# A change to a kernel

A Trainium2 kernel in Tile. Each change is traced through the code before it is run; then its result is given, and at the end why.

## The inputs

From the reference program:

~~~python
D_MODEL = 2048
BATCH = 1
SEQ = 512
DEPTH = 1
POOL_WIDTH = D_MODEL // 2
POOL_WINDOWS = (2, 4, 8, 16)
POOL_GROUPS = len(POOL_WINDOWS)
POOL_GROUP_DIM = POOL_WIDTH // POOL_GROUPS
SB_HEAD_DIM = 128
SB_HEADS = (D_MODEL // 2) // SB_HEAD_DIM
SB_WIDTH = SB_HEADS * SB_HEAD_DIM
N_BRANCHES = 2
IN_WIDTH = POOL_WIDTH + 3 * SB_WIDTH + N_BRANCHES * D_MODEL
D_FF = 4 * D_MODEL
Q_BLOCK = 128
N_MOD = 6
EPS = 1e-6
kernel_name = "hybrid_pool_stickbreak_gated_block"
_drawn_inputs = setup_inputs
def setup_inputs(seed: int = 0) -> dict:
    key = jax.random.key(seed)
    ks = jax.random.split(key, 20)
    f32 = jnp.float32
    L = DEPTH
    def nrm(k, shape, fan_in, gain=1.0):
        return jax.random.normal(k, shape, f32) * (gain * fan_in ** -0.5)
    return {
        "x": jax.random.normal(ks[0], (BATCH, SEQ, D_MODEL), f32),
        "c": jax.random.normal(ks[1], (BATCH, D_MODEL), f32),
        "w_ada": nrm(ks[2], (L, D_MODEL, N_MOD * D_MODEL), D_MODEL, 0.5),
        "b_ada": 0.02 * jax.random.normal(ks[3], (L, N_MOD * D_MODEL), f32),
        "norm1_w": 1.0 + 0.05 * jax.random.normal(ks[4], (L, D_MODEL), f32),
        "w_in": nrm(ks[5], (L, D_MODEL, IN_WIDTH), D_MODEL),
        "q_norm_w": 1.0 + 0.05 * jax.random.normal(ks[6], (L, SB_HEAD_DIM), f32),
        "k_norm_w": 1.0 + 0.05 * jax.random.normal(ks[7], (L, SB_HEAD_DIM), f32),
        "w_pool": nrm(ks[8], (L, POOL_GROUPS, POOL_GROUP_DIM, POOL_GROUP_DIM), POOL_GROUP_DIM),
        "pool_scale": 1.0 + 0.1 * jax.random.normal(ks[9], (L, POOL_WIDTH), f32),
        "w_a_up": nrm(ks[10], (L, POOL_WIDTH, D_MODEL), POOL_WIDTH),
        "w_b_up": nrm(ks[11], (L, SB_WIDTH, D_MODEL), SB_WIDTH),
        "w_o": nrm(ks[12], (L, D_MODEL, D_MODEL), D_MODEL),
        "norm2_w": 1.0 + 0.05 * jax.random.normal(ks[13], (L, D_MODEL), f32),
        "w_ff1": nrm(ks[14], (L, D_MODEL, D_FF), D_MODEL),
        "w_ff2": nrm(ks[15], (L, D_FF, D_MODEL), D_FF),
    }
def setup_inputs(seed=0):
    import zlib
    import numpy as np
    out = dict(_drawn_inputs(seed))
    spreads = {}
    factors = {'norm1_w': 5.35, 'q_norm_w': 8.0, 'k_norm_w': 8.0, 'pool_scale': 3.803, 'norm2_w': 8.0}
    for name, (base, spread) in spreads.items():
        noise = np.random.default_rng([zlib.crc32(name.encode()), seed]).standard_normal(out[name].shape)
        drawn = base * np.exp(spread * noise) if base else spread * noise
        out[name] = __import__('jax').numpy.asarray(drawn.astype(out[name].dtype))
    for name, factor in factors.items():
        out[name] = (out[name] * factor).astype(out[name].dtype)
    return out
~~~

## The kernel

This version passes the check below.

~~~python
import math
from collections import deque
from contextlib import ExitStack
import concourse.bass as bass
import concourse.tile as tile
from concourse import mybir
from concourse.masks import make_identity
from concourse._compat import with_exitstack
F32 = mybir.dt.float32
F32R = mybir.dt.float32r
AF = mybir.ActivationFunctionType
ALU = mybir.AluOpType
PSUM = bass.MemoryType.PSUM
P = 128
T = 512
D = 2048
KT = D // P
NT = T // P
NH = 8
HD = 128
EPS = 1e-6
WINDOWS = (2, 4, 8, 16)
Q0, K0, V0, GA0, GB0 = 1024, 2048, 3072, 4096, 6144
SLOTS = 66
RAW = 4
SPLIT = 5
STAGGER = 9
BLOCKS = (1, 1, 2, 2, 2, 4, 4)
def f(ap):
    return ap.bitcast(F32)
class Item:
    def __init__(self, go, load=None, prep=None, takes=False, frees=False, ticks=0):
        self.go, self.load, self.prep, self.takes, self.frees, self.ticks = go, load, prep, takes, frees, ticks
def spread(main, side, upto=1.0):
    out, n = [], max(1, int(len(main) * upto))
    done = 0
    for i, m in enumerate(main):
        out.append(m)
        want = min(len(side), -(-len(side) * (i + 1) // n))
        out += side[done:want]
        done = want
    return out + side[done:]
def pin_order(tc):
    last = {}
    for ins in list(tc.nc.cur_bb.bb.instructions):
        if type(ins).__name__.startswith("Bass"):
            continue
        if ins.engine in last:
            tc.add_manual_dep(ins, last[ins.engine].name,
                              mybir.DependencyInfo(mybir.DependencyClass.NoSync, mybir.DependencyReason.DATA),
                              reason="program order")
        last[ins.engine] = ins
@with_exitstack
def block_kernel(ctx: ExitStack, tc: tile.TileContext, x, c, w_ada, b_ada, norm1_w, w_in, q_norm_w,
                 k_norm_w, w_pool, pool_scale, w_a_up, w_b_up, w_o, norm2_w, w_ff1, w_ff2, out):
    nc = tc.nc
    x, out = x[0], out[0]
    w_ada, b_ada, w_in, w_pool, w_a_up, w_b_up, w_o, w_ff1, w_ff2 = (
        a[0] for a in (w_ada, b_ada, w_in, w_pool, w_a_up, w_b_up, w_o, w_ff1, w_ff2))
    const = ctx.enter_context(tc.tile_pool(name="const", bufs=1))
    wp = ctx.enter_context(tc.tile_pool(name="wp", bufs=RAW))
    sl = ctx.enter_context(tc.tile_pool(name="sl", bufs=SLOTS))
    acc = ctx.enter_context(tc.tile_pool(name="acc", bufs=4, space=PSUM))
    misc = ctx.enter_context(tc.tile_pool(name="misc", bufs=1, space=PSUM))
    count = [0]
    def name_of(name):
        count[0] += 1
        return f"{name}_{count[0]}"
    def slot(dtype=F32, name="t"):
        return sl.tile([P, T], dtype, tag="slot", name=name_of(name))
    turn = [0]
    def accum():
        turn[0] += 1
        more = phase["banks"]
        if turn[0] % (4 + more) < 4:
            return acc.tile([P, T], F32, tag="acc", name=name_of("ps"))
        return ps_pool().tile([P, T], F32, tag="more", name=name_of("ps"))
    def misc_ps():
        return misc.tile([P, T], F32, tag="misc", name=name_of("pm"))
    def split_into(src, hi, lo, scale=None):
        if scale is None:
            nc.scalar.activation(hi, src, AF.Copy)
            nc.vector.tensor_tensor(lo, src, f(hi), op=ALU.subtract)
        else:
            nc.scalar.activation(hi, src, AF.Copy, scale=scale)
            nc.vector.scalar_tensor_tensor(lo, src, scale, f(hi), op0=ALU.mult, op1=ALU.subtract)
    def split(src, name="s", scale=None):
        hi, lo = slot(F32R, name + "h"), slot(F32R, name + "l")
        split_into(src, hi, lo, scale)
        return hi, lo
    def newton(v, r, t):
        nc.vector.tensor_tensor(t, r, r, op=ALU.mult)
        nc.vector.tensor_tensor(t, t, v, op=ALU.mult)
        nc.vector.tensor_scalar(t, t, -0.5, 1.5, op0=ALU.mult, op1=ALU.add)
        nc.vector.tensor_tensor(r, r, t, op=ALU.mult)
    def rsqrt_table(v, r):
        nc.scalar.activation(r, v, AF.Ln)
        nc.scalar.activation(r, r, AF.Exp, scale=-0.5)
    ident = const.tile([P, P], F32, name="ident")
    make_identity(nc, ident)
    ones = const.tile([P, P], F32, name="ones")
    nc.gpsimd.memset(ones, 1.0)
    ones_r = const.tile([P, P], F32R, name="ones_r")
    nc.vector.tensor_copy(ones_r, ones)
    tri_f = const.tile([P, P], F32, name="tri_f")
    nc.gpsimd.affine_select(out=tri_f, in_=ones, pattern=[[-1, P]], compare_op=ALU.is_gt, fill=0.0,
                            base=0, channel_multiplier=1)
    tri = const.tile([P, P], F32R, name="tri")
    nc.vector.tensor_copy(tri, tri_f)
    rcount = const.tile([P, 16], F32, name="rcount")
    for i in range(16):
        nc.gpsimd.memset(rcount[:, i:i + 1], 1.0 / (i + 1))
    phase = {"sb": None, "ps": None, "banks": 0}
    def open_pools(sb=None, ps=None, banks=0):
        phase["banks"], turn[0] = banks, 0
        for kind, args in (("sb", sb), ("ps", ps)):
            if phase[kind] is not None:
                phase[kind][0].close()
                phase[kind] = None
            if args is not None:
                name, bufs = args
                stack = ExitStack()
                kw = {} if kind == "sb" else {"space": PSUM}
                phase[kind] = (stack, stack.enter_context(tc.tile_pool(name=name, bufs=bufs, **kw)))
    def sb_pool():
        return phase["sb"][1]
    def ps_pool():
        return phase["ps"][1]
    open_pools(("xp", 1), ("st", 3))
    def start_ps():
        return ps_pool().tile([P, T], F32, tag="st", name=name_of("st"))
    va = sb_pool().tile([P, P], F32, name="va")
    vb = sb_pool().tile([P, P], F32, name="vb")
    rows = lambda v: v.rearrange("(a p) -> a p", p=P)
    nc.scalar.dma_start(vb[0:16, :], rows(c[0]))
    nc.scalar.dma_start(vb[16:17, :], q_norm_w)
    nc.scalar.dma_start(vb[17:18, :], k_norm_w)
    nc.scalar.dma_start(vb[18:26, :], rows(pool_scale[0]))
    nc.scalar.dma_start(va[0:96, :], rows(b_ada))
    nc.scalar.dma_start(va[96:112, :], rows(norm1_w[0]))
    nc.scalar.dma_start(va[112:128, :], rows(norm2_w[0]))
    xs = []
    for t in range(NT):
        xs.append(sb_pool().tile([P, D], F32, name=f"x{t}"))
        nc.sync.dma_start(xs[t], x[t * P:(t + 1) * P, :])
    vaT = const.tile([P, P], F32, name="vaT")
    vbT = const.tile([P, 26], F32, name="vbT")
    pv = misc_ps()
    nc.tensor.transpose(pv[:, 0:26], vb[0:26, :], ident[0:26, 0:26])
    nc.vector.tensor_copy(vbT, pv[:, 0:26])
    pv = misc_ps()
    nc.tensor.transpose(pv[:, 0:P], va, ident)
    nc.vector.tensor_copy(vaT, pv[:, 0:P])
    baT, n1T, n2T = vaT[:, 0:96], vaT[:, 96:112], vaT[:, 112:128]
    psT = vbT[:, 18:26]
    sc = const.tile([P, KT], F32, name="sc")
    nc.scalar.activation(sc, vbT[:, 0:16], AF.Sigmoid)
    nc.vector.tensor_tensor(sc, sc, vbT[:, 0:16], op=ALU.mult)
    scz = const.tile([P, KT, 32], F32, name="scz")
    nc.gpsimd.memset(scz, 0.0)
    nc.vector.tensor_copy(scz[:, :, 0:1], sc.rearrange("p (k o) -> p k o", o=1))
    wqk = const.tile([P, 1], F32, name="wqk")
    nc.vector.scalar_tensor_tensor(wqk, vbT[:, 16:17], 1.0 / math.sqrt(HD), vbT[:, 17:18],
                                   op0=ALU.mult, op1=ALU.mult)
    a1, sh1, a2, sh2 = (const.tile([P, KT], F32, name=n) for n in ("a1", "sh1", "a2", "sh2"))
    def rms_rows(ssq, name):
        rv, rr, rt = (const.tile([P, NT], F32, name=name + n) for n in "vrt")
        nc.vector.tensor_reduce(rv, ssq, axis=mybir.AxisListType.X, op=ALU.add)
        nc.vector.tensor_scalar(rv, rv, 1.0 / D, EPS, op0=ALU.mult, op1=ALU.add)
        rsqrt_table(rv, rr)
        newton(rv, rr, rt)
        diag = slot(name="diag")
        for t in range(NT):
            nc.vector.tensor_scalar(diag[:, t * P:(t + 1) * P], ident, rr[:, t:t + 1], None, op0=ALU.mult)
        pr = misc_ps()
        nc.tensor.matmul(pr, lhsT=ones, rhs=diag, start=True, stop=True)
        rb = slot(name="rb")
        nc.vector.tensor_copy(rb, pr)
        return rb
    def raw_tile():
        return wp.tile([P, 2 * T], F32, tag="raw", name=name_of("raw"))
    def load_raw(w, k0, nk, c0, width):
        raw = raw_tile()
        r = w[k0 * P:(k0 + nk) * P, :]
        view = raw[:, 0:nk * width].rearrange("p (a n) -> p a n", n=width)
        runs = (c0,) if isinstance(c0, int) else c0
        n = width // len(runs)
        for i, cc in enumerate(runs):
            nc.sync.dma_start(view[:, :, i * n:(i + 1) * n], r[:, cc:cc + n].rearrange("(a p) n -> p a n", p=P))
        return raw
    def split_tiles():
        return (wp.tile([P, T], F32R, tag="whi", name=name_of("whi"), bufs=SPLIT),
                wp.tile([P, T], F32R, tag="wlo", name=name_of("wlo"), bufs=SPLIT))
    def products(ps, lh, ll, rh, rl, start, stop):
        nc.tensor.matmul(ps, lhsT=lh, rhs=rh, start=start, stop=False)
        nc.tensor.matmul(ps, lhsT=lh, rhs=rl, start=False, stop=False)
        nc.tensor.matmul(ps, lhsT=ll, rhs=rh, start=False, stop=stop)
    def group(w, c0, act, evac, k_lo, k_hi, w_k0=0, token_major=False, ticks=1):
        ps, items = [None] * 4, []
        for k0 in range(k_lo, k_hi, 2):
            nk, cell = min(2, k_hi - k0), {}
            def load(k0=k0, nk=nk, cell=cell):
                cell["raw"] = load_raw(w, w_k0 + k0, nk, c0, T)
            for kk in range(nk):
                def prep(kk=kk, cell=cell):
                    cell[kk] = split_tiles()
                    split_into(cell["raw"][:, kk * T:(kk + 1) * T], *cell[kk])
                def go(k=k0 + kk, kk=kk, cell=cell):
                    wh, wl = cell[kk]
                    ah, al = act[k]
                    for i in range(4):
                        if k == k_lo:
                            ps[i] = accum()
                        cols = slice(i * P, (i + 1) * P)
                        if token_major:
                            products(ps[i], ah[:, cols], al[:, cols], wh, wl, k == k_lo, k == k_hi - 1)
                        else:
                            products(ps[i], wh[:, cols], wl[:, cols], ah, al, k == k_lo, k == k_hi - 1)
                        if k == k_hi - 1:
                            evac(i, ps[i])
                items.append(Item(go, load if kk == 0 else None, prep, kk == 0, kk == nk - 1, ticks))
        return items
    def do(fn, *args):
        return Item(lambda: fn(*args))
    def ada(section, k0, nk, finish, on_pe=False, extra=None):
        width = nk * P
        col0 = section * D + k0 * P
        per = min(KT, 2 * T // width)
        st, items = {}, []
        for c0 in range(0, KT, per):
            cell = {}
            def load(c0=c0, cell=cell):
                cell["raw"] = load_raw(w_ada, c0, per, col0, width)
            def go(c0=c0, cell=cell):
                if not st:
                    st["sum"] = start_ps() if on_pe else slot(name="ada")
                s = st["sum"]
                for kk in range(per):
                    k = c0 + kk
                    raw = cell["raw"][:, kk * width:(kk + 1) * width]
                    if on_pe:
                        j = k % 4
                        nc.tensor.matmul(s[32 * j:32 * (j + 1), 0:width], lhsT=scz[:, k, :], rhs=raw,
                                         start=k < 4, stop=k >= KT - 4, tile_position=(0, 32 * j),
                                         skip_group_check=True)
                    elif k == 0:
                        nc.vector.tensor_scalar(s[:, 0:width], raw, sc[:, 0:1], None, op0=ALU.mult)
                    else:
                        nc.vector.scalar_tensor_tensor(s[:, 0:width], raw, sc[:, k:k + 1], s[:, 0:width],
                                                       op0=ALU.mult, op1=ALU.add)
            if on_pe:
                items.append(Item(go, load, takes=True, frees=True))
            else:
                items.append(Item(None, load, go, takes=True, frees=True))
        def end():
            s = st["sum"]
            if on_pe:
                part = slot(name="ada")
                nc.scalar.activation(part[:, 0:width], s[:, 0:width], AF.Copy)
                s = part
            finish(s)
        items.append(Item(end, extra) if on_pe else Item(None, extra, end))
        return items
    def ada_columns(section, k0, nk, dest, norm=None, on_pe=False):
        def finish(s):
            pr = misc_ps()
            for j in range(nk):
                nc.tensor.matmul(pr[:, j:j + 1], lhsT=s[:, j * P:(j + 1) * P], rhs=ones[:, 0:1],
                                 start=True, stop=True)
            bias = baT[:, section * KT + k0:section * KT + k0 + nk]
            o = dest[:, k0:k0 + nk]
            if norm is None:
                nc.vector.tensor_tensor(o, pr[:, 0:nk], bias, op=ALU.add)
            else:
                nc.vector.scalar_tensor_tensor(o, pr[:, 0:nk], 1.0, bias, op0=ALU.add, op1=ALU.add)
                nc.vector.tensor_tensor(o, o, norm[:, k0:k0 + nk], op=ALU.mult)
        return ada(section, k0, nk, finish, on_pe)
    def ada_rows(section, kb, dest):
        col0, cell = section * D + kb * T, {}
        def load():
            cell["b"] = slot(name="brow")
            nc.sync.dma_start(cell["b"][0:1, :], b_ada[col0:col0 + T].rearrange("(o n) -> o n", o=1))
        def finish(s):
            nc.vector.tensor_tensor(s[0:1, :], s[0:1, :], cell["b"][0:1, :], op=ALU.add)
            sh, sl_ = split(s, "adr")
            pr = misc_ps()
            nc.tensor.matmul(pr, lhsT=ones_r, rhs=sh, start=True, stop=False)
            nc.tensor.matmul(pr, lhsT=ones_r, rhs=sl_, start=False, stop=True)
            dest[kb] = slot(name="gate")
            nc.scalar.activation(dest[kb], pr, AF.Copy)
        return ada(section, 4 * kb, 4, finish, extra=load)
    side, waiting = [], deque()
    clock = {"now": 0, "next": 0}
    def tick():
        clock["now"] += 1
        if waiting and clock["now"] >= clock["next"] and waiting[0][0]():
            _, makers, gap = waiting.popleft()
            side.extend(m() for m in makers)
            clock["next"] = clock["now"] + gap
        for g in list(side):
            try:
                next(g)
            except StopIteration:
                side.remove(g)
    def drain():
        while side or waiting:
            tick()
    def each(fn, args):
        def steps():
            for a in args:
                fn(a)
                yield
        return steps()
    h = [None] * KT
    xT = [slot(name="xT") for _ in range(KT)]
    ssq = const.tile([P, NT, 4], F32, name="ssq")
    for half in range(2):
        ts = (2 * half, 2 * half + 1)
        cols = slice(half * 256, half * 256 + 256)
        for t in ts:
            for j in range(4):
                nc.scalar.activation(slot(name="junk"), xs[t][:, j * T:(j + 1) * T], AF.Square,
                                     accum_out=ssq[:, t, j:j + 1])
        for k in range(0, KT, 2):
            pt = start_ps()
            for kk in range(2):
                for i, t in enumerate(ts):
                    o = kk * 256 + i * P
                    nc.tensor.transpose(pt[:, o:o + P], xs[t][:, (k + kk) * P:(k + kk + 1) * P], ident)
            nc.scalar.activation(xT[k][:, cols], pt[:, 0:256], AF.Copy)
            nc.vector.tensor_copy(xT[k + 1][:, cols], pt[:, 256:512])
    rb1 = rms_rows(ssq, "n1")
    def make_h(k):
        nc.vector.scalar_tensor_tensor(xT[k], xT[k], a1[:, k:k + 1], rb1, op0=ALU.mult, op1=ALU.mult)
        hh, hl = slot(F32R, "hh"), slot(F32R, "hl")
        nc.scalar.activation(hh, xT[k], AF.Identity, bias=sh1[:, k:k + 1])
        nc.vector.scalar_tensor_tensor(hl, xT[k], sh1[:, k:k + 1], f(hh), op0=ALU.add, op1=ALU.subtract)
        h[k] = (hh, hl)
    first = {n: [None] * 4 for n in ("qk0", "v0", "qk1", "v1")}
    plan = ((("qk0"), (Q0, K0), False), ("v0", V0, True), ("qk1", (Q0 + 256, K0 + 256), False),
            ("v1", V0 + 512, True))
    def add_up(tiles, begin):
        def evac(i, ps):
            if begin:
                tiles[i] = slot(name="sum")
                nc.scalar.activation(tiles[i], ps, AF.Copy)
            else:
                nc.vector.tensor_tensor(tiles[i], ps, tiles[i], op=ALU.add)
        return evac
    stream = []
    starts = [sum(BLOCKS[:b]) for b in range(len(BLOCKS))]
    def ada_block(b):
        k0, nk = starts[b], BLOCKS[b]
        return (ada_columns(1, k0, nk, a1, n1T, on_pe=True)
                + ada_columns(0, k0, nk, sh1, on_pe=nk < 4)
                + [do(make_h, k) for k in range(k0, k0 + nk)])
    stream += ada_block(0)
    for b, (k0, nk) in enumerate(zip(starts, BLOCKS)):
        main = []
        for n, cols, tm in plan:
            main += group(w_in, cols, h, add_up(first[n], b == 0), k0, k0 + nk, token_major=tm, ticks=0)
        stream += spread(main, ada_block(b + 1), 0.8) if b + 1 < len(BLOCKS) else main
    OFF = (0, 512, 1024, 896)
    W5 = 1280
    qk = {}
    vraw, vs = {}, {}
    kq = {}
    attn, attn_s = [None] * NH, [None] * NH
    def put(store, key):
        store[key] = [None] * 4
        def evac(i, ps):
            store[key][i] = slot(name="pr")
            nc.scalar.activation(store[key][i], ps, AF.Copy)
        return evac
    def split_v(g):
        vs[g] = [None] * NT
        def one(i):
            vs[g][i] = split(vraw[g][i], "v")
        return each(one, range(NT))
    def keys(p):
        st = kq[p] = {"k": [None, None]}
        kv, rk, kt = (const.tile([P, 8], F32, name=f"{n}{p}") for n in ("kv", "rk", "kt"))
        for i in range(2):
            sq = slot(name="ksq")
            nc.scalar.activation(sq, qk[p][2 + i], AF.Square)
            yield
            pk = misc_ps()
            for s in range(NT):
                nc.tensor.matmul(pk[:, s:s + 1], lhsT=sq[:, s * P:(s + 1) * P], rhs=ones[:, 0:1],
                                 start=True, stop=True)
            st["k"][i] = split(qk[p][2 + i], "k")
            yield
            nc.vector.tensor_scalar(kv[:, 4 * i:4 * i + 4], pk[:, 0:4], 1.0 / HD, EPS, op0=ALU.mult, op1=ALU.add)
        rsqrt_table(kv, rk)
        newton(kv, rk, kt)
        st["rk"] = rk
        yield
    def wide(dtype=F32, name="w"):
        return sb_pool().tile([P, W5], dtype, tag="at", name=name_of(name))
    def zps(name):
        return ps_pool().tile([P, 1536], F32, tag="z", name=name_of(name))
    def before_query(t):
        for s in range(NT):
            d = t[:, OFF[s]:OFF[s] + P]
            nc.gpsimd.affine_select(out=d, in_=d, pattern=[[1, P]], compare_op=ALU.is_gt, fill=0.0,
                                    base=0, channel_multiplier=-1)
    def head(p, i):
        hd = 2 * p + i
        g, hc = hd // 4, (hd % 4) * P
        span = [slice(OFF[s], OFF[s] + T - s * P) for s in range(NT)]
        q = qk[p][i]
        sq = slot(name="sq")
        nc.scalar.activation(sq, q, AF.Square)
        yield
        sqh, sql = split(sq, "sq")
        yield
        pq = misc_ps()
        nc.tensor.matmul(pq, lhsT=ones_r, rhs=sqh, start=True, stop=False)
        nc.tensor.matmul(pq, lhsT=ones_r, rhs=sql, start=False, stop=True)
        yield
        v, r = slot(name="qv"), slot(name="qr")
        nc.vector.tensor_scalar(v, pq, 1.0 / HD, EPS, op0=ALU.mult, op1=ALU.add)
        rsqrt_table(v, r)
        yield
        newton(v, r, sq)
        nc.vector.scalar_tensor_tensor(r, q, wqk, r, op0=ALU.mult, op1=ALU.mult)
        yield
        qh, ql = split(r, "qn")
        yield
        kh, kl = kq[p]["k"][i]
        z = zps("z")
        for s in range(NT):
            ks, ts = slice(s * P, (s + 1) * P), slice(s * P, T)
            products(z[:, span[s]], kh[:, ks], kl[:, ks], qh[:, ts], ql[:, ts], True, True)
        yield
        zs = wide(name="zs")
        for s in range(NT):
            nc.scalar.activation(zs[:, span[s]], z[:, span[s]], AF.Copy,
                                 scale=kq[p]["rk"][:, 4 * i + s:4 * i + s + 1])
        yield
        t1 = wide(name="t1")
        nc.scalar.activation(t1, zs, AF.Abs)
        yield
        nc.scalar.activation(t1, t1, AF.Exp, scale=-1.0)
        yield
        nc.scalar.activation(t1, t1, AF.Ln, bias=1.0)
        yield
        nl = wide(name="nl")
        nc.vector.scalar_tensor_tensor(nl, zs, 0.0, t1, op0=ALU.max, op1=ALU.add)
        nc.vector.scalar_tensor_tensor(zs, zs, 0.0, t1, op0=ALU.min, op1=ALU.subtract)
        before_query(nl)
        yield
        nh, nlo = wide(F32R, "nh"), wide(F32R, "nlo")
        split_into(nl, nh, nlo)
        yield
        suf = zps("suf")
        for s in range(NT):
            o = suf[:, span[s]]
            for j in range(s, NT):
                lhs, oo = tri if j == s else ones_r, o[:, (j - s) * P:]
                nc.tensor.matmul(oo, lhsT=lhs, rhs=nh[:, span[j]], start=j == s, stop=False)
                nc.tensor.matmul(oo, lhsT=lhs, rhs=nlo[:, span[j]], start=False, stop=j == NT - 1)
        yield
        nc.vector.tensor_tensor(zs, zs, suf[:, 0:W5], op=ALU.subtract)
        yield
        nc.scalar.activation(zs, zs, AF.Exp)
        before_query(zs)
        yield
        ah, al = wide(F32R, "ah"), wide(F32R, "al")
        split_into(zs, ah, al)
        yield
        po = misc_ps()
        for s in range(NT):
            vh, vl = vs[g][s]
            products(po[:, s * P:], vh[:, hc:hc + P], vl[:, hc:hc + P], ah[:, span[s]], al[:, span[s]],
                     s == 0, s == NT - 1)
        yield
        attn[hd] = slot(name="attn")
        nc.scalar.activation(attn[hd], po, AF.Copy)
        yield
    def after_start():
        open_pools(("at", 5), ("zps", 1))
        qk[0], qk[1], vraw[0], vraw[1] = (first[n] for n in ("qk0", "qk1", "v0", "v1"))
        for hd in range(NH):
            p, i = hd // 2, hd % 2
            makers = [lambda p=p, i=i: head(p, i)]
            if i == 0:
                makers.insert(0, lambda p=p: keys(p))
            if hd % 4 == 0:
                makers.insert(0, lambda g=hd // 4: split_v(g))
            waiting.append((lambda p=p: p in qk and qk[p][3] is not None, makers, STAGGER))
    stream.append(do(after_start))
    us, pieces = {}, [None] * 8
    yp = [None] * 8
    def pool_steps(g2):
        for i in range(4):
            u, w = us[g2][i], WINDOWS[2 * g2 + i // 2]
            cur, step = u, 1
            while step < w:
                nxt = slot(name="us")
                nc.vector.tensor_copy(nxt[:, 0:step], cur[:, 0:step])
                nc.vector.tensor_tensor(nxt[:, step:], cur[:, step:], cur[:, 0:T - step], op=ALU.add)
                cur, step = nxt, 2 * step
                if step in (4, 16):
                    yield
            pd = slot(name="pd")
            nc.vector.tensor_tensor(pd[:, 0:w - 1], cur[:, 0:w - 1], rcount[:, 0:w - 1], op=ALU.mult)
            nc.vector.tensor_tensor(pd[:, 0:w - 1], pd[:, 0:w - 1], u[:, 0:w - 1], op=ALU.subtract)
            nc.vector.scalar_tensor_tensor(pd[:, w - 1:], cur[:, w - 1:], 1.0 / w, u[:, w - 1:],
                                           op0=ALU.mult, op1=ALU.subtract)
            pieces[4 * g2 + i] = split(pd, "pd")
            yield
    def mix(g):
        cell = {}
        def load():
            cell["raw"] = load_raw(w_pool[g], 0, 2, 0, 256)
        def prep():
            cell["w"] = split_tiles()
            split_into(cell["raw"][:, 0:T], *cell["w"])
        def go():
            wh, wl = cell["w"]
            for e in range(2):
                pm = accum()
                for ci in range(2):
                    cols = slice(ci * 256 + e * P, ci * 256 + (e + 1) * P)
                    products(pm, wh[:, cols], wl[:, cols], *pieces[2 * g + ci], ci == 0, ci == 1)
                yp[2 * g + e] = split(pm, "yp", psT[:, 2 * g + e:2 * g + e + 1])
        return [Item(go, load, prep, True, True)]
    sig = {}
    def put_sig(kind, j):
        def evac(i, ps):
            s = sig[kind, 4 * j + i] = slot(name="sig")
            nc.scalar.activation(s, ps, AF.Sigmoid)
        return evac
    def win(cols, evac):
        return group(w_in, cols, h, evac, 0, KT)
    stream += win((Q0 + 512, K0 + 512), put(qk, 2))
    stream += win((Q0 + 768, K0 + 768), put(qk, 3))
    stream += win(0, put(us, 0))
    stream += win(512, put(us, 1))
    stream += win(GA0, put_sig("a", 0))
    stream.append(do(drain))
    merged, ms = [None] * KT, [None] * KT
    gate1, gate2 = [None] * 4, [None] * 4
    stream.append(do(lambda: open_pools(("mg", 1), ("pb", 3), 3)))
    def merged_tile(n):
        return sb_pool().tile([P, T], F32, name=f"merged_{n}")
    def put_ya(j):
        def evac(i, ps):
            n = 4 * j + i
            s = sig.pop(("a", n))
            if merged[n] is None:
                merged[n] = merged_tile(n)
            nc.vector.tensor_tensor(merged[n], ps, s, op=ALU.mult)
        return evac
    def put_ga(j):
        def evac(i, ps):
            n = 4 * j + i
            merged[n] = sig["a", n] = merged_tile(n)
            nc.scalar.activation(merged[n], ps, AF.Sigmoid)
        return evac
    def put_yb(j):
        def evac(i, ps):
            n = 4 * j + i
            s = sig.pop(("b", n))
            nc.vector.tensor_tensor(s, ps, s, op=ALU.mult)
            nc.vector.tensor_tensor(merged[n], merged[n], s, op=ALU.add)
        return evac
    def split_attn(i):
        attn_s[i] = split(attn[i], "at")
    def split_merged(n):
        ms[n] = split(merged[n], "ms")
    stream.append(do(lambda: side.append(pool_steps(0))))
    stream += win(GA0 + T, put_ga(1))
    stream.append(do(drain))
    stream += mix(0) + mix(1)
    stream.append(do(lambda: side.append(pool_steps(1))))
    stream += win(GA0 + 2 * T, put_ga(2))
    stream.append(do(drain))
    stream += mix(2) + mix(3)
    main = []
    main += win(GA0 + 3 * T, put_ga(3))
    for j in range(4):
        main += group(w_a_up, T * j, yp, put_ya(j), 0, 8)
    side_ada = []
    for kb in range(2):
        side_ada += ada_columns(4, 4 * kb, 4, a2, n2T)
        side_ada += ada_columns(3, 4 * kb, 4, sh2)
    stream += spread(main, side_ada)
    main = [do(lambda: side.append(each(split_attn, range(NH))))]
    for j in range(4):
        main += win(GB0 + T * j, put_sig("b", j))
        if j == 3:
            main.append(do(lambda: side.append(each(split_merged, range(12)))))
        main += group(w_b_up, T * j, attn_s, put_yb(j), 0, 8, ticks=2)
    side_ada = []
    for kb in range(4):
        side_ada += ada_rows(2, kb, gate1)
    for kb in range(2, 4):
        side_ada += ada_columns(4, 4 * kb, 4, a2, n2T)
        side_ada += ada_columns(3, 4 * kb, 4, sh2)
    stream += spread(main, side_ada, 0.9)
    stream.append(do(drain))
    stream += [do(split_merged, n) for n in range(12, 16)]
    x2 = [[None] * 4 for _ in range(NT)]
    x2T, h2 = [None] * KT, [None] * KT
    ssq2 = const.tile([P, NT, 4], F32, name="ssq2")
    def load_x2(j):
        def load():
            for t in range(NT):
                x2[t][j] = slot(name="x2")
                nc.sync.dma_start(x2[t][j], x[t * P:(t + 1) * P, T * j:T * (j + 1)])
        return Item(lambda: None, load)
    def put_o(j):
        def evac(t, ps):
            tmp = slot(name="wo")
            nc.vector.tensor_tensor(tmp, ps, gate1[j], op=ALU.mult)
            nc.vector.tensor_tensor(x2[t][j], x2[t][j], tmp, op=ALU.add)
            nc.scalar.activation(tmp, x2[t][j], AF.Square, accum_out=ssq2[:, t, j:j + 1])
        return evac
    def transpose_x2(k):
        pt = ps_pool().tile([P, T], F32, tag="pt", name=name_of("pt"))
        for t in range(NT):
            nc.tensor.transpose(pt[:, t * P:(t + 1) * P], x2[t][k // 4][:, k % 4 * P:(k % 4 + 1) * P], ident)
        x2T[k] = slot(name="x2T")
        nc.scalar.activation(x2T[k], pt, AF.Copy, scale=a2[:, k:k + 1])
    stream.append(do(lambda: open_pools(None, ("pt2", 3))))
    main = []
    for j in range(4):
        items = [load_x2(j)] + group(w_o, T * j, ms, put_o(j), 0, KT, token_major=True, ticks=0)
        if j:
            items[4:4] = [do(transpose_x2, k) for k in range(4 * j - 4, 4 * j)]
        main += items
    side_ada = []
    for kb in range(4):
        side_ada += ada_rows(5, kb, gate2)
    stream += spread(main, side_ada, 0.9)
    stream += [do(transpose_x2, k) for k in range(12, 16)]
    def second_norm():
        rb = rms_rows(ssq2, "n2")
        for k in range(KT):
            nc.vector.tensor_tensor(x2T[k], x2T[k], rb, op=ALU.mult)
            hh, hl = slot(F32R, "h2h"), slot(F32R, "h2l")
            nc.scalar.activation(hh, x2T[k], AF.Identity, bias=sh2[:, k:k + 1])
            nc.vector.scalar_tensor_tensor(hl, x2T[k], sh2[:, k:k + 1], f(hh), op0=ALU.add, op1=ALU.subtract)
            h2[k] = (hh, hl)
    stream.append(do(second_norm))
    HC = 8
    CHUNKS = 4 * KT // HC
    stream.append(do(lambda: open_pools(("hp", 2 * HC), ("pc", 3), 3)))
    def put_hidden(hid, j):
        def evac(i, ps):
            r = slot(name="relu")
            nc.scalar.activation(r, ps, AF.Relu)
            nc.vector.tensor_tensor(r, r, r, op=ALU.mult)
            hh, hl = (sb_pool().tile([P, T], F32R, tag="hid", name=name_of("hid")) for _ in range(2))
            split_into(r, hh, hl)
            hid[4 * j + i] = (hh, hl)
        return evac
    def put_out(ch, j):
        def evac(t, ps):
            tmp = slot(name="ff")
            nc.vector.tensor_tensor(tmp, ps, gate2[j], op=ALU.mult)
            nc.vector.tensor_tensor(x2[t][j], x2[t][j], tmp, op=ALU.add)
            if ch == CHUNKS - 1:
                nc.scalar.dma_start(out[t * P:(t + 1) * P, T * j:T * (j + 1)], x2[t][j])
        return evac
    for ch in range(CHUNKS):
        hid = [None] * HC
        for j in range(HC // 4):
            stream += group(w_ff1, (ch * HC + 4 * j) * P, h2, put_hidden(hid, j), 0, KT, ticks=0)
        for j in range(4):
            stream += group(w_ff2, T * j, hid, put_out(ch, j), 0, HC, ch * HC, token_major=True, ticks=0)
    loaded = taken = prepped = ahead = 0
    def load_next():
        nonlocal loaded, taken
        s = stream[loaded]
        if s.load:
            s.load()
            taken += s.takes
        loaded += 1
    def prep_next():
        nonlocal prepped, ahead, taken
        s = stream[prepped]
        if s.prep:
            s.prep()
            ahead += s.go is not None
            taken -= s.frees
        prepped += 1
    for i, it in enumerate(stream):
        while loaded <= i:
            load_next()
        while prepped <= i:
            prep_next()
        while loaded < len(stream) and (not stream[loaded].takes or taken < RAW):
            load_next()
        if it.go:
            it.go()
            ahead -= it.prep is not None
        if not it.prep:
            taken -= it.frees
        while prepped < loaded and ahead < SPLIT - 1:
            prep_next()
        for _ in range(it.ticks):
            tick()
    open_pools()
    pin_order(tc)
_INS = ["x", "c", "w_ada", "b_ada", "norm1_w", "w_in", "q_norm_w", "k_norm_w", "w_pool", "pool_scale",
        "w_a_up", "w_b_up", "w_o", "norm2_w", "w_ff1", "w_ff2"]
_OUTS = [((1, T, D), "float32")]
def kernel(**inputs):
    import numpy as _np
    import concourse.bacc as _bacc
    import concourse.tile as _tile
    from concourse import mybir as _mybir
    from concourse.bass_utils import run_bass_kernel_spmd as _run
    nc = _bacc.Bacc("TRN2", target_bir_lowering=False, num_devices=1)
    arrays, args = {}, []
    for name in _INS:
        a = _np.ascontiguousarray(inputs[name])
        arrays[f"in_{name}_dram"] = a
        args.append(nc.dram_tensor(f"in_{name}_dram", a.shape, _mybir.dt.from_np(a.dtype), kind="ExternalInput").ap())
    for i, (shape, dtype) in enumerate(_OUTS):
        dt = _mybir.dt.from_np(_np.dtype(dtype))
        args.append(nc.dram_tensor(f"out_{i}_dram", shape, dt, kind="ExternalOutput").ap())
    with _tile.TileContext(nc) as tc:
        block_kernel(tc, *args)
    r = _run(nc, [arrays], core_ids=[0])
    got = tuple(r.results[0][f"out_{i}_dram"] for i in range(len(_OUTS)))
    return got[0]
~~~

## The check

Each version is built for the chip and then run in the instruction-level simulator with its race detector on. The run must end, and the outputs must be finite and agree with the reference within bounds. A version can fail by a data race, a semaphore race, a deadlock, NaN or inf, wrong values, a read of memory that it has not written, or a refusal by the build. The simulator fills memory that was never written with NaN and refuses most reads of bytes that still belong to an earlier tile. Tile gives a tile its slot at its first write; tiles of one tag take their slots in the order in which the code first writes them, while other ready work may be reordered; a deadlock over slots is found when the kernel is built.

## Change 1, to the kernel above

~~~diff
--- before.py
+++ after.py
@@ -29,7 +29,7 @@
 def f(ap):
     return ap.bitcast(F32)
 class Item:
-    def __init__(self, go, load=None, prep=None, takes=False, frees=False, ticks=0):
+    def __init__(self, go, load=None, prep=None, takes=None, frees=None, ticks=0):
         self.go, self.load, self.prep, self.takes, self.frees, self.ticks = go, load, prep, takes, frees, ticks
 def spread(main, side, upto=1.0):
     out, n = [], max(1, int(len(main) * upto))
@@ -177,17 +177,18 @@
         rb = slot(name="rb")
         nc.vector.tensor_copy(rb, pr)
         return rb
-    def raw_tile():
-        return wp.tile([P, 2 * T], F32, tag="raw", name=name_of("raw"))
-    def load_raw(w, k0, nk, c0, width):
-        raw = raw_tile()
+    raw_free = {"wp": RAW, "rx": 0}
+    def load_raw(cell, w, k0, nk, c0, width):
+        cell["pool"] = "wp" if raw_free["wp"] > 0 else "rx"
+        raw_free[cell["pool"]] -= 1
+        pool = wp if cell["pool"] == "wp" else sb_pool()
+        raw = cell["raw"] = pool.tile([P, 2 * T], F32, tag="raw", name=name_of("raw"))
         r = w[k0 * P:(k0 + nk) * P, :]
         view = raw[:, 0:nk * width].rearrange("p (a n) -> p a n", n=width)
         runs = (c0,) if isinstance(c0, int) else c0
         n = width // len(runs)
         for i, cc in enumerate(runs):
             nc.sync.dma_start(view[:, :, i * n:(i + 1) * n], r[:, cc:cc + n].rearrange("(a p) n -> p a n", p=P))
-        return raw
     def split_tiles():
         return (wp.tile([P, T], F32R, tag="whi", name=name_of("whi"), bufs=SPLIT),
                 wp.tile([P, T], F32R, tag="wlo", name=name_of("wlo"), bufs=SPLIT))
@@ -200,7 +201,7 @@
         for k0 in range(k_lo, k_hi, 2):
             nk, cell = min(2, k_hi - k0), {}
             def load(k0=k0, nk=nk, cell=cell):
-                cell["raw"] = load_raw(w, w_k0 + k0, nk, c0, T)
+                load_raw(cell, w, w_k0 + k0, nk, c0, T)
             for kk in range(nk):
                 def prep(kk=kk, cell=cell):
                     cell[kk] = split_tiles()
@@ -218,7 +219,8 @@
                             products(ps[i], wh[:, cols], wl[:, cols], ah, al, k == k_lo, k == k_hi - 1)
                         if k == k_hi - 1:
                             evac(i, ps[i])
-                items.append(Item(go, load if kk == 0 else None, prep, kk == 0, kk == nk - 1, ticks))
+                items.append(Item(go, load if kk == 0 else None, prep,
+                                  cell if kk == 0 else None, cell if kk == nk - 1 else None, ticks))
         return items
     def do(fn, *args):
         return Item(lambda: fn(*args))
@@ -230,7 +232,7 @@
         for c0 in range(0, KT, per):
             cell = {}
             def load(c0=c0, cell=cell):
-                cell["raw"] = load_raw(w_ada, c0, per, col0, width)
+                load_raw(cell, w_ada, c0, per, col0, width)
             def go(c0=c0, cell=cell):
                 if not st:
                     st["sum"] = start_ps() if on_pe else slot(name="ada")
@@ -249,9 +251,9 @@
                         nc.vector.scalar_tensor_tensor(s[:, 0:width], raw, sc[:, k:k + 1], s[:, 0:width],
                                                        op0=ALU.mult, op1=ALU.add)
             if on_pe:
-                items.append(Item(go, load, takes=True, frees=True))
+                items.append(Item(go, load, takes=cell, frees=cell))
             else:
-                items.append(Item(None, load, go, takes=True, frees=True))
+                items.append(Item(None, load, go, takes=cell, frees=cell))
         def end():
             s = st["sum"]
             if on_pe:
@@ -347,6 +349,8 @@
             else:
                 nc.vector.tensor_tensor(tiles[i], ps, tiles[i], op=ALU.add)
         return evac
+    open_pools(("rx", 8), ("st", 3))
+    raw_free["rx"] = 8
     stream = []
     starts = [sum(BLOCKS[:b]) for b in range(len(BLOCKS))]
     def ada_block(b):
@@ -489,7 +493,7 @@
             if hd % 4 == 0:
                 makers.insert(0, lambda g=hd // 4: split_v(g))
             waiting.append((lambda p=p: p in qk and qk[p][3] is not None, makers, STAGGER))
-    stream.append(do(after_start))
+    stream.append(Item(after_start, lambda: raw_free.update(rx=-99)))
     us, pieces = {}, [None] * 8
     yp = [None] * 8
     def pool_steps(g2):
@@ -513,7 +517,7 @@
     def mix(g):
         cell = {}
         def load():
-            cell["raw"] = load_raw(w_pool[g], 0, 2, 0, 256)
+            load_raw(cell, w_pool[g], 0, 2, 0, 256)
         def prep():
             cell["w"] = split_tiles()
             split_into(cell["raw"][:, 0:T], *cell["w"])
@@ -525,7 +529,7 @@
                     cols = slice(ci * 256 + e * P, ci * 256 + (e + 1) * P)
                     products(pm, wh[:, cols], wl[:, cols], *pieces[2 * g + ci], ci == 0, ci == 1)
                 yp[2 * g + e] = split(pm, "yp", psT[:, 2 * g + e:2 * g + e + 1])
-        return [Item(go, load, prep, True, True)]
+        return [Item(go, load, prep, cell, cell)]
     sig = {}
     def put_sig(kind, j):
         def evac(i, ps):
@@ -671,34 +675,36 @@
             stream += group(w_ff1, (ch * HC + 4 * j) * P, h2, put_hidden(hid, j), 0, KT, ticks=0)
         for j in range(4):
             stream += group(w_ff2, T * j, hid, put_out(ch, j), 0, HC, ch * HC, token_major=True, ticks=0)
-    loaded = taken = prepped = ahead = 0
+    loaded = prepped = ahead = 0
     def load_next():
-        nonlocal loaded, taken
+        nonlocal loaded
         s = stream[loaded]
         if s.load:
             s.load()
-            taken += s.takes
         loaded += 1
+    def free(cell):
+        if cell:
+            raw_free[cell["pool"]] += 1
     def prep_next():
-        nonlocal prepped, ahead, taken
+        nonlocal prepped, ahead
         s = stream[prepped]
         if s.prep:
             s.prep()
             ahead += s.go is not None
-            taken -= s.frees
+            free(s.frees)
         prepped += 1
     for i, it in enumerate(stream):
         while loaded <= i:
             load_next()
         while prepped <= i:
             prep_next()
-        while loaded < len(stream) and (not stream[loaded].takes or taken < RAW):
+        while loaded < len(stream) and (not stream[loaded].takes or max(raw_free.values()) > 0):
             load_next()
         if it.go:
             it.go()
             ahead -= it.prep is not None
         if not it.prep:
-            taken -= it.frees
+            free(it.frees)
         while prepped < loaded and ahead < SPLIT - 1:
             prep_next()
         for _ in range(it.ticks):
~~~

### Trace

1. The diff, hunk by hunk.
 - `Item`: the defaults of `takes` and `frees` become `None`; both now hold a cell dict instead of a bool.
 - `load_raw(cell, ...)`: chooses tag "raw" in `wp` (4 buffers) or in the current `sb_pool()`, counts in `raw_free`, and sets `cell["pool"]` and `cell["raw"]`.
 - `group`, `ada` and `mix`: pass `cell` as `takes` and `frees`.
 - Before `stream = []`: `open_pools(("rx", 8), ("st", 3))` closes "xp" and the first "st", and `raw_free["rx"] = 8`.
 - `after_start` becomes an Item whose load sets rx to -99.
 - The driver: `taken` is dropped, `free(cell)` added, and the load throttle reads `not stream[loaded].takes or max(raw_free.values()) > 0`.

2. Space of the new pool. "xp" held 4 × 8192 + 2 × 512 = 33792 bytes per partition, and "rx" needs 8 × 4096 = 32768. They succeed each other, so the peak does not grow. PSUM keeps 4 + 1 + 3 = 8 banks. This closes.

3. Is anything of "xp" read after it closes? `va` and `vb` are last read by their transposes, and `xs` by the Square activations and the transposes of the `half` loop, all written before the new call. `rms_rows` uses slots and misc. `start_ps` looks the pool up when called, so later calls get the new "st". This closes.

4. Legality of the new operands. A raw tile in "rx" is SBUF F32 [128, 1024], the same shape as in `wp`, written by `nc.sync.dma_start` and read by PE, ACT and DVE as before. No engine rule is touched.

5. Does the intended counting bind? In the before version `takes` was `True` or `False`. In `group` the cell comes from `nk, cell = min(2, k_hi - k0), {}`, so it is an empty dict. It receives its first key only inside `load_raw`, at `cell["pool"] = ...`, which runs from `s.load()`. The driver tests `not stream[loaded].takes` before that load. An empty dict is falsy, so `not {}` is True and the `or` never reaches `max(raw_free.values())`. `ada` has `cell = {}` and `mix` has `cell = {}`, with the same effect. `free` tests `if cell:` after the load, when the cell is filled, so that side works. The throttle on loads therefore never stops.

6. First trip, i = 0. `loaded` becomes 1, then the inner while runs `load_next` to `len(stream)`. Every weight load of the kernel is written before the first matmul of item 0.
 Loads 1 to 4 (block 0: nk = 1, width 128, per = 8, two loads for each of the two sections) take wp from 4 to 0.
 Then `spread(main, ada_block(1), 0.8)` has 4 main items and 7 side items, n = 3, giving m0, three side items, m1, two, m2, two, m3. Its eight loads are m0, ada c0, ada c8, m1, ada c0, ada c8, m2, m3: rx tiles 1 to 8, and rx becomes 0.
 The next load finds wp = 0 and chooses "rx" again, giving -1. The first phase alone has 64 ada loads and 36 group loads, so 96 go to the 8 rx buffers. The load of `after_start` then sets -99, and all later loads also see wp = 0, so they too become tiles of "rx".

7. Could this merely be slow, with Tile making tile 9 wait for tile 1? Nothing is forced yet: the sync queue would wait while other engines work. The other loads in the stream must be examined. `ada_rows` has `cell["b"] = slot(name="brow")` with a `nc.sync.dma_start`, and `load_x2` writes sixteen `x2` slots on the same queue. These 8 + 16 slot tiles are now first written, in code order, before every slot written by a `go` or a later step. Tiles of tag "slot" are first written in that order, and `pin_order` chains each engine's instructions in program order, so these DMAs stand behind the raw loads on sync.

8. What can run before those DMAs? After item 0's `go`, `prep_next` proceeds until `ahead` reaches `SPLIT - 1` = 4, so m0, m1, m2 and m3 are split early. They use "whi"/"wlo", five buffers each, not slots. That frees rx tiles 1, 4, 7 and 8, so the ninth rx load can proceed.
 rx tile 10 needs another buffer; in rotation that is tile 2's, read by the block 1 ada matmuls. In PE order those come after `finish` of block 0, whose matmul reads `part`. `part` is `slot(name="ada")`, written by ACT in `end`, after the x2 and brow tiles in tag order.

9. Should any free buffer serve instead of the rotation? Tiles 4, 7 and 8 could then carry three more loads, rx tiles 10 to 12. Tiles 2, 3, 5 and 6 remain held, since their matmuls stand behind `part` on PE. The four wp buffers do not help, because these loads belong to "rx". Loads then stop at rx tile 13, far short of the brow and x2 DMAs. The finding does not depend on how a buffer is picked.

10. The cycle: sync waits for an rx buffer; that buffer waits for PE's block 1 ada matmuls; PE waits for `part`; `part` waits for its turn in "slot" behind brow and x2; those wait on sync behind the blocked load. Reordering cannot open it, because `pin_order` fixes sync and PE and the tag fixes first writes. The edges are known at build time.

11. Remaining place: `after_start` closes "rx" through `open_pools(("at", 5), ...)` while weights for later phases still sit in it as unread tiles. That is a second fault, and what the builder does with such a use is not in the printed lines. With a working throttle, `rx=-99` would have kept later loads in wp, and all earlier cells would have been consumed before the close.

12. Weighing. The riskiest line is `not stream[loaded].takes` on an empty dict; it disables the throttle on every schedule. The certain consequence is a slot cycle at the build. The use of a closed pool could instead surface as a refusal, or less likely as a stale read. The forecast is a deadlock found when the kernel is built.

Verdict before the run: it deadlocks (chance of passing: 3 in 100).

### Result

The version deadlocked.

~~~text
DeadlockException: Deadlock detected!
Tile raw_70_368 (needed by I-369, InstDMACopy from kernel.py::191) is waiting for a slot of tag 'raw' of pool 'rx' (bufs=8); all of that tag's slots are held by raw_59_344, raw_60_346, raw_62_350, raw_63_352, raw_66_359, raw_67_362, raw_68_364, raw_69_366.
If the tiles on a line above must be live at the same time, raise bufs= for their tag or give some of them another tag.
  line 732, in kernel: with _tile.TileContext(nc) as tc:
~~~

## Trying a fix

Step 5 found the fault: an empty `takes` cell is falsy, so loads never stop. As step 9 counts, `raw_70_368` is rx tile 13; holders 59, 60, 62 and 63 are tiles 2, 3, 5 and 6. `free` tests a filled cell, so only the throttle needs `is None`.

~~~diff
--- before.py
+++ after.py
@@ -699,5 +699,5 @@
         while prepped <= i:
             prep_next()
-        while loaded < len(stream) and (not stream[loaded].takes or max(raw_free.values()) > 0):
+        while loaded < len(stream) and (stream[loaded].takes is None or max(raw_free.values()) > 0):
             load_next()
         if it.go:
~~~

With the identity test, at most 4 + 8 raw tiles are held, and each new one follows its predecessor's last reader in code. The load of `after_start` sets rx to -99, and at most 8 frees leave it negative, so later loads use wp. All rx cells are consumed before the close. The first phase needs roughly 50 of 66 slots. The remaining risk is an unseen limit on the longer run of preps and loads, which weighs little. Chance of passing: 91 in 100.

The patched version passed the check.

The run confirms that the identity test alone lets the build finish and the outputs agree; the patched version was not run on a chip. The patch cures the fault, since the counts in `raw_free` now stop the loads, and adds no order beyond the intended throttle. The eight extra buffers stay, so nothing of the change is given up. It does not prove the forecast's slot estimate. No other printed place needs mending.

## Why change 1 failed

The deciding rule is Python's, as the code uses it: an empty dict is false, and the cell gets its first key only in the load that the test was meant to hold back. The cycle over "slot" then follows from Tile's rule that tiles of one tag are first written in code order, together with `pin_order`, which fixes sync and PE. Before the change, `takes` was a bool beside `taken < RAW`, so the same `not` was safe.

On a chip. The build stops while the instructions are being ordered, so no program exists and nothing reaches a chip.

The trace in hindsight. The forecast was right. Step 5 decided it. Step 8 is false in "in rotation that is tile 2's" if it is read as the buffer that tile 10 got: tile 10 took a released buffer, while tile 2 still held its own. Step 9 put that right. Recounts agree: 64 + 36 loads less 4 is 96, and 8 + 16 slot tiles. The message settles that released buffers are reused out of rotation. Step 11's second fault was not reached, because the build stopped first. The patched version lacks it: with the throttle working, `rx=-99` sends later loads to `wp`, and the earlier cells are consumed before `after_start` closes the pool.

To carry over. When a flag is replaced by a container that is filled later, check every truth test on it at the moment it runs: an empty dict is false, and here that switched off the throttle on buffer loads.
